# A change to a kernel

A Trainium2 kernel in Tile. Each change is traced through the code before it is run; then its result is given, and at the end why.

## The inputs

From the reference program:

~~~python
D_MODEL = 1024
BATCH = 1
SEQ = 1024
DEPTH = 1
N_MIXERS = 4
QBLOCK = 128
NORM_EPS = 1e-6
NEG_BIG = -1e30
F32 = jnp.float32
DA_HEADS = 8
DA_HEAD_DIM = 64
DA_IN_WIDTH = 3 * DA_HEADS * 2 * DA_HEAD_DIM
NSA_HEADS = 16
NSA_KV_GROUPS = 2
NSA_HEAD_DIM = 64
NSA_QBLOCK = 64
CMP_BLOCK = 32
CMP_STRIDE = 16
CMP_HIDDEN = 256
SEL_BLOCK = 64
N_SELECT = 8
WINDOW = 512
NSA_IN_WIDTH = NSA_HEADS * NSA_HEAD_DIM + 6 * NSA_KV_GROUPS * NSA_HEAD_DIM + 3 * NSA_HEADS
GDN_HEADS = 8
GDN_HEAD_DIM = 128
GDN_CHUNK = 64
GDN_IN_WIDTH = 4 * GDN_HEADS * GDN_HEAD_DIM + 2 * GDN_HEADS
CONV_WIDTH = 4
LRU_WIDTH = D_MODEL
LRU_BLOCKS = 4
LRU_C = 8.0
N_GROUPS = 4
EXPERTS_PER_GROUP = 4
N_EXPERTS = N_GROUPS * EXPERTS_PER_GROUP
TOP_K_IN_GROUP = 2
D_EXPERT = 512
kernel_name = 'hybrid_interleaved_diffattn_nsa_gdn_rglru_hmoe'
~~~

The reference program's inputs, by name, type and shape:

~~~text
x: float32 [1, 1024, 1024]
norm_mix: float32 [1, 1024]
norm_ffn: float32 [1, 1024]
da_w_in: float32 [1, 1024, 3072]
da_q_norm: float32 [1, 64]
da_k_norm: float32 [1, 64]
da_lambda_q1: float32 [1, 64]
da_lambda_k1: float32 [1, 64]
da_lambda_q2: float32 [1, 64]
da_lambda_k2: float32 [1, 64]
da_subln: float32 [1, 128]
da_w_out: float32 [1, 1024, 1024]
nsa_w_in: float32 [0, 1024, 1840]
nsa_q_norm: float32 [0, 64]
nsa_k_norm: float32 [0, 3, 64]
nsa_cmp_pos: float32 [0, 2, 32, 64]
nsa_cmp_w1: float32 [0, 2, 2048, 256]
nsa_cmp_w2: float32 [0, 2, 256, 64]
nsa_w_out: float32 [0, 1024, 1024]
gdn_w_in: float32 [0, 1024, 4112]
gdn_conv_w: float32 [0, 4, 3072]
gdn_a_log: float32 [0, 8]
gdn_dt_bias: float32 [0, 8]
gdn_out_norm: float32 [0, 128]
gdn_w_out: float32 [0, 1024, 1024]
lru_w_in: float32 [0, 1024, 2048]
lru_conv_w: float32 [0, 4, 1024]
lru_conv_b: float32 [0, 1024]
lru_w_a: float32 [0, 4, 256, 256]
lru_b_a: float32 [0, 1024]
lru_w_x: float32 [0, 4, 256, 256]
lru_b_x: float32 [0, 1024]
lru_lambda: float32 [0, 1024]
lru_w_out: float32 [0, 1024, 1024]
moe_w_group: float32 [1, 1024, 4]
moe_b_group: float32 [1, 4]
moe_w_router: float32 [1, 1024, 16]
moe_b_router: float32 [1, 16]
moe_w_gate: float32 [1, 16, 1024, 512]
moe_w_up: float32 [1, 16, 1024, 512]
moe_w_down: float32 [1, 16, 512, 1024]
~~~

## The kernel

This version passes the check below. Parts that the changes do not touch are left out, as marked.

~~~python
from contextlib import ExitStack
import concourse.bass as bass
import concourse.tile as tile
from concourse import mybir
from concourse._compat import with_exitstack
F32 = mybir.dt.float32
F32R = mybir.dt.float32r
BF = mybir.dt.bfloat16
I32 = mybir.dt.int32
AF = mybir.ActivationFunctionType
OP = mybir.AluOpType
AX = mybir.AxisListType
PSUM = bass.MemoryType.PSUM
DRAM = bass.MemoryType.DRAM
T = 1024
D = 1024
H = 8
NT = T // 128
NK = D // 128
LAMBDA_INIT = 0.2
EPS = 1e-6
NE = 16
FE = 512
CAP = 140
REM = CAP - 128
XW = D + NE
RSQRT_MAGIC = 0x5F3759DF
@with_exitstack
def trunk_layer_kernel(ctx, tc, a, out, dbg=None):
    nc = tc.nc
    vec, act, pool, pe, sp = nc.vector, nc.scalar, nc.gpsimd, nc.tensor, nc.sync
    ctx.enter_context(tc.manual_schedule())
    cst = ctx.enter_context(tc.tile_pool(name="cst", bufs=1))
    dram = ctx.enter_context(tc.tile_pool(name="dram", bufs=1, space=DRAM))
    def f(ap):
        return ap.bitcast(F32)
    uid = [0]
    def rsqrt(src, n, pl, tag, eng=None, bufs=2):
        eng = eng or pool
        t = pl.tile([128, 2, n], F32, name="rs_" + tag, bufs=bufs)
        y, u = t[:, 0], t[:, 1]
        eng.tensor_scalar(y.bitcast(I32), src.bitcast(I32), -0.5, float(RSQRT_MAGIC), op0=OP.mult, op1=OP.add)
        for _ in range(3):
            eng.tensor_mul(u, y, y)
            if eng is pool:
                eng.tensor_mul(u, u, src)
                eng.tensor_scalar(u, u, -0.5, 1.5, op0=OP.mult, op1=OP.add)
                eng.tensor_mul(y, y, u)
            else:
                eng.scalar_tensor_tensor(u, u, -0.5, src, op0=OP.mult, op1=OP.mult)
                eng.scalar_tensor_tensor(y, u, 1.5, y, op0=OP.add, op1=OP.mult)
        return y
    ident = cst.tile([128, 128], F32, name="ident")
    pool.memset(ident, 0.0)
    pool.affine_select(ident, ident, pattern=[[1, 128]], compare_op=OP.not_equal, fill=1.0,
                       base=0, channel_multiplier=-1)
    o_dram = dram.tile([H - 2, 128, T], F32, name="o_dram")
    xn_dram = dram.tile([T, XW], F32, name="xn_dram")
    xin = a["x"].rearrange("b (t p) d -> (b t) p d", p=128)
    w_in = a["da_w_in"].rearrange("o (c p) (s h e) -> p (o c) s h e", p=128, s=3, h=H)
    big = ctx.enter_context(tc.tile_pool(name="big", bufs=8))
    wp = ctx.enter_context(tc.tile_pool(name="wp", bufs=11))
    def big_tile(shape, dt, name):
        return big.tile(shape, dt, name=name, tag="b8")
    def w_tile(shape, dt, name):
        return wp.tile(shape, dt, name=name, tag="w")
    rt = ctx.enter_context(tc.tile_pool(name="rt", bufs=1))
    wr = rt.tile([128, NK, 20], F32, name="wr")
    b20 = rt.tile([128, 20], F32, name="b20")
    gcol = rt.tile([128, NK], F32, name="gcol")
    ramp = rt.tile([128, 4], F32, name="ramp")
    before = rt.tile([128, 128], BF, name="before")
    ones = rt.tile([128, 128], BF, name="ones")
    slot1 = rt.tile([128, CAP], BF, name="slot1")
    tokp = rt.tile([128, NT, 4], BF, name="tokp")
    dump = rt.tile([128, 2], F32, name="dump")
    rmask = rt.tile([128, 4], F32, name="rmask")
    thr = rt.tile([128, 8], F32, name="thr")
    rank1 = rt.tile([128, NT, NE], F32, name="rank1")
    cnt1 = rt.tile([128, NE], F32, name="cnt1")
    ia = rt.tile([128, NE, 4], F32, name="ia")
    ir = rt.tile([128, 4, 4], F32, name="ir")
    gidx = rt.tile([128, NE + 4], I32, name="gidx")
    sidx = rt.tile([128, NE + 4], I32, name="sidx")
    nround = rt.tile([128, 1], I32, name="nround")
    def routing_constants():
        with nc.allow_non_contiguous_dma(reason="small vectors"):
            sp.dma_start(gcol, a["norm_ffn"].rearrange("o (c p) -> p (o c)", p=128))
            sp.dma_start(wr[:, :, 0:4], a["moe_w_group"].rearrange("o (c p) g -> p (o c) g", p=128))
            sp.dma_start(wr[:, :, 4:20], a["moe_w_router"].rearrange("o (c p) g -> p (o c) g", p=128))
            for n, lo, k in (("moe_b_group", 0, 4), ("moe_b_router", 4, 16)):
                sp.dma_start(b20[:, lo:lo + k], bass.AP(tensor=a[n].tensor, offset=a[n].offset,
                                                          ap=[[0, 128], [1, k]]))
        pool.tensor_mul(wr, wr, gcol[:, :, None].to_broadcast([128, NK, 20]))
        imp = dict(allow_small_or_imprecise_dtypes=True)
        pool.iota(ramp, pattern=[[-1, 4]], base=4, channel_multiplier=0, **imp)
        pool.iota(thr, pattern=[[CAP, 8]], base=CAP, channel_multiplier=0, **imp)
        pool.iota(slot1, pattern=[[1, CAP]], base=1, channel_multiplier=0, **imp)
        pool.iota(dump[:, 0:1], pattern=[[0, 1]], base=T, channel_multiplier=1, **imp)
        pool.iota(dump[:, 1:2], pattern=[[0, 1]], base=-T, channel_multiplier=-1, **imp)
        pool.memset(ones, 1.0)
        pool.affine_select(before, ones, pattern=[[1, 128]], compare_op=OP.is_gt, fill=0.0,
                           base=0, channel_multiplier=-1)
        pool.memset(rmask, 1.0)
        pool.affine_select(rmask, rmask, pattern=[[-REM, 4]], compare_op=OP.is_ge, fill=0.0,
                           base=0, channel_multiplier=1)
        pool.affine_select(rmask, rmask, pattern=[[REM, 4]], compare_op=OP.is_ge, fill=0.0,
                           base=REM - 1, channel_multiplier=-1)
        pool.iota(tokp[:, :, 0], pattern=[[1, NT]], base=0, channel_multiplier=0, **imp)
        pool.iota(tokp[:, :, 1], pattern=[[0, NT]], base=0, channel_multiplier=1, **imp)
        pool.memset(tokp[:, :, 2:4], 1.0)
        pool.memset(cnt1, 1.0)
    order = [4 * j + b for b in range(4) for j in range(4)]
    def index_masks(t):
        pm = w_tile([128, NE * CAP], BF, "pm")
        def main(e):
            vec.tensor_scalar(pm[:, e * 128:e * 128 + 128], slot1[:, :128], rank1[:, t, e:e + 1], None,
                              op0=OP.is_equal)
        def rem():
            vec.tensor_tensor(pm[:, NE * 128:].rearrange("p (b j s) -> p b j s", b=4, j=4),
                              slot1[:, None, None, 128:].to_broadcast([128, 4, 4, REM]),
                              rank1[:, t].rearrange("p (j b) -> p b j", b=4)[:, :, :, None].to_broadcast([128, 4, 4, REM]),
                              op=OP.is_equal)
        return pm, [lambda: main(order[0]), rem] + [lambda e=e: main(e) for e in order[1:]]
    def index_add(t, pm, ps_pool, tag, first, part=None):
        ps = ps_pool.tile([128, NE + 4, 4], F32, name="ix", tag=tag, bufs=1)
        lo, hi = {None: (0, NE), 0: (0, 1), 1: (1, NE)}[part]
        for e in range(lo, hi):
            pe.matmul(ps[:, e], lhsT=pm[:, e * 128:e * 128 + 128], rhs=tokp[:, t], start=True, stop=True)
        if part != 1:
            for b in range(4):
                m = NE * 128 + b * 4 * REM
                pe.matmul(ps[:4 * REM, NE + b], lhsT=pm[:, m:m + 4 * REM], rhs=tokp[:, t], start=True, stop=True)
        if first:
            vec.tensor_copy(ia, ps[:, :NE])
            vec.tensor_copy(ir[:4 * REM], ps[:4 * REM, NE:])
        else:
            vec.tensor_add(ia[:, lo:hi], ps[:, lo:hi], ia[:, lo:hi])
            if part != 1:
                vec.tensor_add(ir[:4 * REM], ps[:4 * REM, NE:], ir[:4 * REM])
    def gather_index(lo, hi):
        src, p = (ia[:, lo:hi], 128) if hi <= NE else (ir, 4 * REM)
        u = rt.tile([128, NE], F32, name="ixu", bufs=2)[:p, :hi - lo]
        vec.scalar_tensor_tensor(u, src[:p, :, 0], 128.0, src[:p, :, 1], op0=OP.mult, op1=OP.add)
        vec.tensor_copy(gidx[:p, lo:hi], u)
    def scatter_index():
        for p, lo, n, src in ((128, 0, NE, ia), (4 * REM, NE, 4, ir)):
            u = rt.tile([128, 2, NE], F32, name="ixs", bufs=2)
            tok, d = u[:p, 0, :n], u[:p, 1, :n]
            vec.scalar_tensor_tensor(tok, src[:p, :, 0], 128.0, src[:p, :, 1], op0=OP.mult, op1=OP.add)
            vec.tensor_scalar(d, src[:p, :, 2], dump[:p, 1:2], dump[:p, 0:1], op0=OP.mult, op1=OP.add)
            vec.tensor_add(sidx[:p, lo:lo + n], tok, d)
    hT = {}
    es_ps, es_att = ExitStack(), ExitStack()
    if True:
        psS = es_ps.enter_context(tc.tile_pool(name="psS", bufs=2, space=PSUM))
        psQ = es_ps.enter_context(tc.tile_pool(name="psQ", bufs=1, space=PSUM))
        att = es_att.enter_context(tc.tile_pool(name="att", bufs=1))
        bias = att.tile([128, T], F32, name="bias")
        pool.iota(bias, pattern=[[1, T]], base=-(T - 128), channel_multiplier=-1,
                  allow_small_or_imprecise_dtypes=True)
        pool.affine_select(bias, bias, pattern=[[-1, T]], compare_op=OP.is_ge, fill=-1e30,
                           base=T - 128, channel_multiplier=1)
        W = {}
        WC = ((0, 3), (3, 6), (6, 8))
        def load_w(h):
            for j, (c0, c1) in enumerate(WC):
                if j < 2:
                    r = w_tile([128, 3, 384], F32, "wraw")
                else:
                    r = att.tile([128, 2, 384], F32, name="wraw2")
                for c in range(c0, c1):
                    sp.dma_start(r[:, c - c0].rearrange("p (s e) -> p s e", s=3), w_in[:, c, :, h, :])
                W["r", h, j] = r
        def split_w(h, c):
            j = c // 3
            if c % 3 == 0:
                W["H", h, j] = w_tile([128, 3, 384], F32R, "wH")
                W["L", h, j] = w_tile([128, 3, 384], F32R, "wL")
            wh, wl, r = W["H", h, j][:, c % 3], W["L", h, j][:, c % 3], W["r", h, j][:, c % 3]
            g = gm[:, c:c + 1]
            act.activation(wh, r, AF.Copy, scale=g)
            vec.scalar_tensor_tensor(wl, r, g, f(wh), op0=OP.mult, op1=OP.subtract)
        xt, RX = {}, {}
        def load_x(t):
            xt[t] = w_tile([128, D], F32, "xraw")
            sp.dma_start(xt[t], xin[t])
        def norm_x(tiles, eng):
            n = len(tiles)
            ss = att.tile([128, 2], F32, name="ssx", bufs=2)[:, :n]
            for i, t in enumerate(tiles):
                sq = att.tile([128, D], F32, name="sqx", tag="pdT", bufs=2)
                act.activation(sq, xt[t], AF.Square, accum_out=ss[:, i:i + 1])
            eng.tensor_scalar(ss, ss, 1.0 / D, EPS, op0=OP.mult, op1=OP.add)
            r = rsqrt(ss, n, att, f"x{n}", eng, 8)
            for i, t in enumerate(tiles):
                RX[t] = r[:, i:i + 1]
        def transpose_x(t):
            x = xt[t]
            hT[t] = big_tile([128, 2, NK, 128], F32R, "hT")
            both = []
            if t % 2 and t < 4:
                p8 = psS.tile([128, NK, 128], F32, name="tp8", tag="sc")
            for g in range(2):
                ps = p8[:, 4 * g:4 * g + 4] if t % 2 and t < 4 else psQ.tile([128, 4, 128], F32, name="tp", bufs=2)
                for k in range(4):
                    c = 4 * g + k
                    pe.transpose(ps[:, k], x[:, c * 128:(c + 1) * 128], ident)
                both.append((ps, hT[t][:, 0, 4 * g:4 * g + 4], hT[t][:, 1, 4 * g:4 * g + 4]))
            for ps, hh, hl in both:
                act.activation(hh, ps, AF.Copy)
            for ps, hh, hl in both:
                vec.tensor_sub(hl, ps, f(hh))
        gm8 = att.tile([NK, 128], F32, name="gm8")
        sp.dma_start(gm8, a["norm_mix"].rearrange("o (c p) -> (o c) p", p=128))
        gm = att.tile([128, NK], F32, name="gm")
        gq = att.tile([128, 2], F32, name="gq")
        sub08 = cst.tile([128, 1], F32, name="sub08")
        nlam = cst.tile([128, 1], F32, name="nlam")
        AH, AL, KM, VV = {}, {}, {}, {}
        QK, SS = {}, {}
        LEAD = 4
        def qkv(h, t, part):
            if part == 0:
                if h == 0 and t < LEAD and t % 2:
                    qkv.ps = psQ.tile([128, 384], F32, name="qkv", tag="po", bufs=1)
                elif (8 * h + t >= LEAD and (t - LEAD) % NT in (0, 2)):
                    qkv.ps = psS.tile([128, 384], F32, name="qkv", tag="sc")
                else:
                    qkv.ps = psQ.tile([128, 384], F32, name="qkv", tag="qkv", bufs=1)
# ... lines 231 to 235 left out
            if part == 1:
                rs = RX[t]
                if t % 2 == 0:
                    QK[h, t // 2] = att.tile([128, 2, 4, 64], F32, name="qk", bufs=2)
                    SS[h, t // 2] = att.tile([128, 2, 4], F32, name="ssq", bufs=2)
                qk = QK[h, t // 2][:, t % 2]
                act.activation(qk.rearrange("p a b -> p (a b)"), ps[:, :256], AF.Copy, scale=rs)
                v = att.tile([128, 2, 128], F32R, name="vHL", bufs=13)
                vb = att.tile([128, 128], BF, name="vb", bufs=13)
# ... lines 245 to 247 left out
                sq = att.tile([128, 4, 64], F32, name="sqk")
# ... lines 249 to 251 left out
        QN = {}
        def qk_norm(h, p):
            ss = SS.pop((h, p)).rearrange("p a b -> p (a b)")
            pool.tensor_scalar(ss, ss, 1.0 / 64, EPS, op0=OP.mult, op1=OP.add)
            rs = rsqrt(ss, 8, att, "qk").rearrange("p (a b) -> p a b", a=2)
            qk = QK.pop((h, p))
            qn = att.tile([128, 2, 4, 2, 64], F32, name="qn")
            QN[h, p] = qn
            for j in range(2):
                pool.tensor_mul(qn[:, j], qk[:, j][:, :, None, :].to_broadcast([128, 4, 2, 64]),
                                rs[:, j][:, :, None, None].to_broadcast([128, 4, 2, 64]))
        def qk_transpose(h, p):
            qn = QN.pop((h, p))
            if p == 0:
                KM[h] = att.tile([128, 2, T], F32R, name="KM")
            ahp = att.tile([128, 2, 2, 128], F32R, name="AH", bufs=2)
            alp = att.tile([128, 2, 2, 128], F32R, name="AL", bufs=2)
            both = []
            for j in range(2):
                ps = psQ.tile([128, 4, 128], F32, name="tp", bufs=2)
# ... lines 272 to 283 left out
        S, SC, PDT, OU, SM = {}, {}, {}, {}, {}
        def scores(h, t):
# ... lines 286 to 288 left out
            st = [att.tile([128, T], F32, name=f"st{c}", bufs=2 - c) for c in range(2)]
            S[h, t] = st[0]
            if h not in SM:
                SM[h] = att.tile([128, NT, 4], F32, name="sm", bufs=2)
            sm = SM[h][:, t]
            nm = att.tile([128, 2], F32, name="nm", bufs=2)
            tiles = []
            for c in range(2):
                if n == 2 or c == 0:
                    p2 = psS.tile([128, 2, 512], F32, name="sc")
# ... lines 299 to 305 left out
        def biased(h, t, c):
            st, sm, nm, tiles, n, wc, w = SC[h, t]
            sv = st[c][:, :w].rearrange("p (n w) -> p n w", n=n)
            bv = bias[:, T - w:].rearrange("p (n w) -> p n w", n=n)
            vec.tensor_tensor_reduce(sv, tiles[c][:, :n, :wc], bv, -1.0, 3e38, OP.add, OP.min, nm[:, c:c + 1])
        def expo(h, t, c):
            st, sm, nm, tiles, n, wc, w = SC[h, t]
            act.activation(st[c][:, :w], st[c][:, :w], AF.Exp, scale=-1.0, bias=nm[:, c:c + 1],
                           accum_out=sm[:, c:c + 1])
        def combine(h, t):
            st, sm, nm, tiles, n, wc, w = SC.pop((h, t))
            vec.reciprocal(sm[:, 2:3], sm[:, 1:2])
            vec.scalar_tensor_tensor(sm[:, 3:4], sm[:, 0:1], nlam, sm[:, 2:3], op0=OP.mult, op1=OP.mult)
            vec.scalar_tensor_tensor(st[0][:, :w], st[1][:, :w], sm[:, 3:4], st[0][:, :w],
                                     op0=OP.mult, op1=OP.add)
        def pd_transpose(h, t):
            st = S.pop((h, t))
            ph = att.tile([128, NT, 128], F32R, name="pdH", tag="pdT", bufs=2)
            pl = att.tile([128, NT, 128], BF, name="pdL", bufs=2)
            PDT[h, t] = ph, pl
            for g in range(0, t + 1, 4):
                n = min(4, t + 1 - g)
                ps = psQ.tile([128, 4, 128], F32, name="tp", tag="po" if t < 4 else "tp", bufs=1 if t < 4 else 2)
                for k in range(n):
                    pe.transpose(ps[:, k], st[:, (g + k) * 128:(g + k + 1) * 128], ident)
                act.activation(ph[:, g:g + n], ps[:, :n], AF.Copy)
                vec.tensor_sub(pl[:, g:g + n], ps[:, :n], f(ph[:, g:g + n]))
        def pv(h, t):
            if h not in OU:
                OU[h] = {}, att.tile([128, NT], F32, name="sso", bufs=2)
            ou, sso = OU[h]
            if t % 4 == 0:
                ou[t // 4] = att.tile([128, 4, 128], F32, name="ou", bufs=3)
            ph, pl = PDT.pop((h, t))
            ps = psQ.tile([128, 2, 128], F32, name="po", bufs=1)
# ... lines 341 to 353 left out
            sq = att.tile([128, 128], F32, name="sqo")
            act.activation(sq, o, AF.Square, accum_out=sso[:, t:t + 1])
        ON = {}
        def o_norm(h):
            ou, sso = OU[h]
            sm = SM.pop(h)
            e = att.tile([128, 2, NT], F32, name="epso")
            pool.tensor_mul(e[:, 0], sm[:, :, 0], sm[:, :, 0])
            pool.tensor_scalar(e[:, 0], e[:, 0], EPS, None, op0=OP.mult)
            pool.tensor_scalar(e[:, 1], sso, 1.0 / 128, None, op0=OP.mult)
            pool.tensor_add(e[:, 0], e[:, 0], e[:, 1])
            r = rsqrt(e[:, 0], NT, att, "o")
            for g in range(2):
                pool.tensor_mul(ou[g], ou[g], r[:, 4 * g:4 * g + 4, None].to_broadcast([128, 4, 128]))
        def o_transpose(h):
            ou, sso = OU.pop(h)
            oT = att.tile([128, T], F32, name="oT")
            for g in range(2):
                ps = psQ.tile([128, 4, 128], F32, name="tp", bufs=2)
                for k in range(4):
                    pe.transpose(ps[:, k], ou[g][:, k], ident)
                act.activation(oT[:, 512 * g:512 * g + 512], ps.rearrange("p a b -> p (a b)"), AF.Copy,
                               scale=sub08)
            ON[h] = oT
            if h < H - 2:
                sp.dma_start(o_dram[h], oT)
# ... lines 380 to 382 left out
        def load_gain():
            R["gain"] = w_tile([128, D], F32, "gffn")
            g = a["norm_ffn"]
            sp.dma_start(R["gain"], bass.AP(tensor=g.tensor, offset=g.offset, ap=[[0, 128], [1, D]]))
        def load_wout(k):
            wo["r", k] = w_tile([128, 2, 512], F32, "woraw")
            c, d = 2 * (k % 4), 512 * (k // 4)
            sp.dma_start(wo["r", k], w_out[:, c:c + 2, d:d + 512])
        def split_wout(k):
            wo[k] = big_tile([128, 2, 2, 512], F32R, "wo")
            r = wo.pop(("r", k))
            act.activation(wo[k][:, 0], r, AF.Copy)
            vec.tensor_sub(wo[k][:, 1], r, f(wo[k][:, 0]))
        def load_o(t):
            ORAW[t] = att.tile([128, H - 2, 128], F32, name="oraw")
            sp.dma_start(ORAW[t], o_view[:, :H - 2, t * 128:(t + 1) * 128])
        def load_res(t):
            xr[t] = w_tile([128, D], F32, "xres")
            sp.dma_start(xr[t], xin[t])
        def prep_o(t):
            oh = w_tile([128, H, 128], F32R, "oH")
            r = ORAW.pop(t)
            ol = w_tile([128, H, 128], F32R, "oL")
            for dst, src in ((slice(0, H - 2), r), (slice(H - 2, H - 1), ON[H - 2][:, None, t * 128:(t + 1) * 128])):
                act.activation(oh[:, dst], src, AF.Copy)
                vec.tensor_sub(ol[:, dst], src, f(oh[:, dst]))
            ot[t] = oh, ol
        def o_norm1(t):
            ou, sso = OU[H - 1]
            s0 = SM[H - 1][:, t, 0:1]
            e = att.tile([128, 2], F32, name="eps1", bufs=2)
            pool.tensor_mul(e[:, 0:1], s0, s0)
            pool.tensor_scalar(e[:, 0:1], e[:, 0:1], EPS, None, op0=OP.mult)
            pool.tensor_scalar(e[:, 1:2], sso[:, t:t + 1], 1.0 / 128, None, op0=OP.mult)
            pool.tensor_add(e[:, 0:1], e[:, 0:1], e[:, 1:2])
            r = rsqrt(e[:, 0:1], 1, att, "o1")
            o = ou[t // 4][:, t % 4]
            pool.tensor_scalar(o, o, r, None, op0=OP.mult)
        def o_transpose1(t):
            ou, sso = OU[H - 1]
            oh, ol = ot[t]
            ps = psQ.tile([128, 4, 128], F32, name="tp", bufs=2)
            pe.transpose(ps[:, 0], ou[t // 4][:, t % 4], ident)
            act.activation(oh[:, H - 1], ps[:, 0], AF.Copy, scale=sub08)
            vec.scalar_tensor_tensor(ol[:, H - 1], ps[:, 0], sub08, f(oh[:, H - 1]),
                                     op0=OP.mult, op1=OP.subtract)
        def out_proj(t, half, c0=0, c1=NK):
            if c0 == 0:
                if t < 4 or half == 0:
                    out_proj.ps = psQ.tile([128, 512], F32, name="op", tag="qkv", bufs=1)
                else:
                    out_proj.ps = psS.tile([128, 512], F32, name="op", tag="sc")
# ... lines 435 to 443 left out
        R = {}
        def square(t, half=None):
            if t not in R:
                R[t] = w_tile([128, XW], F32, "xn"), rt.tile([128, 2], F32, name="ss2", bufs=2)
            xn, ss = R[t]
            cs, k = (slice(0, D), 0) if half is None else (slice(512 * half, 512 * half + 512), half)
            junk = xn[:, cs] if half is None else R["T", t][0][:, 4:].rearrange("p a b -> p (a b)")
            act.activation(junk, xr[t][:, cs], AF.Square, accum_out=ss[:, k:k + 1])
        def residual(t):
            ot.pop(t)
            x2 = xr[t]
            sp.dma_start(out[t * 128:(t + 1) * 128], x2)
            if t == NT - 1:
                sp.dma_start(out[T:], x2)
                return
            square(t)
            xn, ss = R[t]
            pool.tensor_scalar(ss[:, 0:1], ss[:, 0:1], 1.0 / D, EPS, op0=OP.mult, op1=OP.add)
            R[t] = xn, rsqrt(ss[:, 0:1], 1, rt, "x2")
        def times_gain(t, x, q):
            pool.tensor_mul(R[t][0][:, :D].rearrange("p (c q) -> p c q", q=128)[:, :, q], x[:, :, q],
                            R["gain"].rearrange("p (q c) -> p c q", c=NK)[:, :, q])
        def route_x(t, halves=(0, 1)):
            if 0 in halves:
                if t < 5:
                    xT = att.tile([128, NK, 128], F32, name="x2T", tag="pdT", bufs=2)
                else:
                    xT = w_tile([128, NK, 128], F32, "x2T")
                R["T", t] = xT, psS.tile([128, NK, 128], F32, name="tp8", tag="sc")
            xT, ps = R["T", t]
            for k in range(4 * halves[0], 4 * halves[-1] + 4):
                pe.transpose(ps[:, k], xr[t][:, k * 128:(k + 1) * 128], ident)
            for g in halves:
                act.activation(xT[:, 4 * g:4 * g + 4], ps[:, 4 * g:4 * g + 4], AF.Copy)
        def logits(t, c0=0, c1=NK):
            if c0 == 0:
                R["l", t] = psQ.tile([128, 32], F32, name="lg", tag="tp", bufs=2)
            for c in range(c0, c1):
                pe.matmul(R["l", t][:, :20], lhsT=R["T", t][0][:, c], rhs=wr[:, c], start=(c == 0), stop=(c == NK - 1))
        fill = []
        class Interleaved:
            def __getattr__(self, name):
                def call(*args, **kw):
                    r = getattr(nc.vector, name)(*args, **kw)
                    if fill:
                        fill.pop(0)()
                    return r
                return call
        def flush():
            while fill:
                fill.pop(0)()
        def route(t):
            if t >= 0:
                logits(t)
                route_b(t)
            flush()
        iv = Interleaved()
        def first_of(eq, name):
            w = rt.tile([128, 5], F32, name=name, bufs=2)
            iv.tensor_tensor_reduce(w[:, :4], eq, ramp, 1.0, 0.0, OP.mult, OP.max, w[:, 4:5])
            iv.tensor_scalar(w[:, :4], w[:, :4], w[:, 4:5], None, op0=OP.is_equal)
            return w[:, :4]
        def route_b(t):
# ... lines 507 to 509 left out
            lg = rt.tile([128, 20], F32, name="lg", bufs=2)
# ... lines 511 to 519 left out
            s = rt.tile([128, 8], F32, name="rs", bufs=2)
            e4 = rt.tile([128, 4], F32, name="e4", bufs=2)
            eq = rt.tile([128, 4], F32, name="eq", bufs=2)
            m = rt.tile([128, 4, 4], F32, name="mx4", bufs=2)
            k = rt.tile([128, 4, 4, 4], F32, name="k16", bufs=2)
            o1, o2, l2, c = (k[:, i] for i in range(4))
            sel = rt.tile([128, 4, 4], BF, name="sel", bufs=2)
            rampb = ramp[:, None, :].to_broadcast([128, 4, 4])
            def wide(x):
                return x[:, :, None].to_broadcast([128, 4, 4])
            iv.tensor_reduce(s[:, 0:1], lg[:, :4], axis=AX.X, op=OP.max, negate=True)
            iv.tensor_reduce(m[:, 0], l16, axis=AX.X, op=OP.max)
            act.activation(e4, lg[:, :4], AF.Exp, bias=s[:, 0:1], accum_out=s[:, 1:2])
            iv.tensor_scalar(eq, lg[:, :4], s[:, 0:1], 0.0, op0=OP.add, op1=OP.is_equal)
            iv.tensor_tensor(o1, l16, wide(m[:, 0]), op=OP.is_equal)
            og = first_of(eq, "og")
            iv.tensor_mul(o1, o1, rampb)
            iv.tensor_reduce(m[:, 1], o1, axis=AX.X, op=OP.max)
            iv.tensor_tensor(o1, o1, wide(m[:, 1]), op=OP.is_equal)
            iv.scalar_tensor_tensor(l2, o1, -1e30, l16, op0=OP.mult, op1=OP.add)
            iv.tensor_reduce(m[:, 2], l2, axis=AX.X, op=OP.max)
            iv.tensor_tensor(o2, l2, wide(m[:, 2]), op=OP.is_equal)
            iv.tensor_sub(m[:, 3], m[:, 2], m[:, 0])
            iv.tensor_mul(o2, o2, rampb)
            iv.tensor_tensor_reduce(e4, og, m[:, 3], 1.0, 0.0, OP.mult, OP.add, s[:, 3:4])
            iv.tensor_reduce(m[:, 1], o2, axis=AX.X, op=OP.max)
            act.activation(s[:, 4:5], s[:, 3:4], AF.Exp)
            iv.reciprocal(s[:, 2:3], s[:, 1:2])
# ... lines 548 to 562 left out
        def route_r(t):
            sv = R.pop(t)
            ps = psQ.tile([128, 32], F32, name="rk", tag="tp", bufs=2)
            pe.matmul(ps[:, :16], lhsT=before, rhs=sv, start=True, stop=True)
            pe.matmul(ps[:, 16:], lhsT=ones, rhs=sv, start=True, stop=True)
            r = rt.tile([128, NE], F32, name="rk1", bufs=2)
            vec.tensor_add(r, ps[:, :16], cnt1)
            vec.tensor_mul(rank1[:, t], r, sv)
            vec.tensor_add(cnt1, ps[:, 16:], cnt1)
            R["pm", t], todo = index_masks(t)
            fill.extend(todo)
        def route_i(t, part=None, tag="po"):
            index_add(t, R["pm", t], psQ, tag, t == 0, part)
        def load_params():
            load_params.lqk = lqk = w_tile([128, 4, 64], F32, "lqk")
            with nc.allow_non_contiguous_dma(reason="small vectors"):
                for i, n in enumerate(("da_lambda_q1", "da_lambda_k1", "da_lambda_q2", "da_lambda_k2")):
                    sp.dma_start(lqk[:, i], bass.AP(tensor=a[n].tensor, offset=a[n].offset, ap=[[0, 128], [1, 64]]))
                for i, n in enumerate(("da_q_norm", "da_k_norm")):
                    for s in range(2):
                        sp.dma_start(gq[64 * s:64 * s + 64, i:i + 1], a[n].rearrange("o d -> d o"))
                sp.dma_start(sub08, a["da_subln"].rearrange("o d -> d o"))
        def lambda_and_gains():
            ld = att.tile([128, 2], F32, name="ld")
            lqk = load_params.lqk
            lj = w_tile([128, 64], F32, "lj")
            for i in range(2):
                vec.tensor_tensor_reduce(lj, lqk[:, 2 * i], lqk[:, 2 * i + 1], 1.0, 0.0, OP.mult, OP.add, ld[:, i:i + 1])
            act.activation(ld, ld, AF.Exp)
            vec.scalar_tensor_tensor(nlam, ld[:, 1:2], -LAMBDA_INIT, ld[:, 0:1], op0=OP.add, op1=OP.subtract)
            vec.scalar_tensor_tensor(gq[:, 0:1], gq[:, 0:1], 0.125, gq[:, 1:2], op0=OP.mult, op1=OP.mult)
            vec.tensor_scalar(sub08, sub08, 1.0 - LAMBDA_INIT, None, op0=OP.mult)
# ... lines 595 to 600 left out
        ps = psQ.tile([128, 4, 128], F32, name="tp", bufs=2)
# ... lines 602 to 607 left out
        def on(f_, g, *args):
            if 0 <= g < NT * H:
                f_(g // NT, g % NT, *args)
        def on1(f_, t, *args):
            if 0 <= t < NT:
                f_(t, *args)
        E0, LATE = NT * H - LEAD, 5
        def more_tokens(q):
            if q + 2 < NT:
                transpose_x(q + 2)
                for tiles in {0: [(2, 3)], 1: [(4, 5)], 3: [(6, 7)]}.get(q, ()):
                    norm_x(tiles, pool)
                if q + 5 < NT:
                    load_x(q + 5)
        def crossings(g, h, t):
            if g % 2 and 0 <= g + 1 < NT * H:
                qk_transpose((g + 1) // NT, (g + 1) % NT // 2)
            if t == (4 if h < H - 1 else 3) and 0 < h < H:
                o_transpose(h - 1)
        for g in range(-LEAD, E0 + LATE):
            h, t = divmod(g, NT)
            q = g + LEAD
            e = g - E0
            if t == 0 and 0 <= h < H:
                vec.tensor_scalar(bias, bias, 0.5, None, op0=OP.mult)
            on(scores, g)
            on(biased, g, 0)
            if g > 2:
                crossings(g, h, t)
            on(expo, g, 0)
            on(biased, g, 1)
            if e >= 0:
                on1(out_proj, e, 0)
            on(qkv, q, 0)
            on(pd_transpose, g - 1)
            on(expo, g, 1)
            on(combine, g)
            if 0 <= h < H - 1:
                if h == 0:
                    chunks = {0: (0, 1), 1: (2,), 2: (3, 4), 3: (5, 6, 7)}.get(t, ())
                else:
                    chunks = {0: (3,), 1: (4,), 2: (5,), 3: (6, 7)}.get(t, ())
                for c in chunks:
                    split_w(h + 1, c)
            if t >= 5 and 0 <= h < H - 2:
                split_w(h + 2, t - 5)
            if 0 < e + NT < NT:
                c = e + NT - 1
                split_wout(c)
                if c + 4 < NK:
                    load_wout(c + 4)
            if e == -1:
                prep_o(0)
            if e >= 0:
                on1(route_x, e - 1)
                on1(route_i, e - 3)
                on1(route_r, e - 2)
                on1(prep_o, e + 1)
                on1(o_transpose1, e + 1)
                on1(load_o, e + 2)
                on1(load_res, e + 1)
                on1(out_proj, e, 1)
                route(e - 1)
                on1(residual, e)
            if q == 0:
                transpose_x(1)
                norm_x([1], pool)
            if g <= 2:
                crossings(g, h, t)
            on(qkv, q, 1)
            on(pv, g - 1)
            if q == 0:
                more_tokens(q)
            if q % 2 and q < NT * H:
                qk_norm(q // NT, q % NT // 2)
            if t == (1 if h < H - 1 else 0) and 0 < h < H:
                o_norm(h - 1)
            if q > 0:
                more_tokens(q)
            if g == -LEAD:
                load_params()
            if g == -LEAD + 1:
                lambda_and_gains()
                load_w(1)
            if e == -2:
                load_o(0)
            if g == 9:
                routing_constants()
            if t == 3 and 0 <= h < H - 2:
                load_w(h + 2)
            if g == E0 - NT - 1:
                load_gain()
                for c in range(4):
                    load_wout(c)
            if e == -1:
                split_wout(NK - 1)
                o_transpose1(0)
                load_o(1)
                load_res(0)
            on1(o_norm1, g - 1 - NT * (H - 1))
        def late(e):
            out_proj(e, 0, 0, 4)
            route_x(e - 1)
            route_i(e - 3)
            route_r(e - 2)
            flush()
            if e == LATE:
                prep_o(e + 1)
                o_transpose1(e + 1)
                load_o(e + 2)
            if e + 1 < NT:
                load_res(e + 1)
            out_proj(e, 0, 4, NK)
            route(e - 1)
            out_proj(e, 1)
            residual(e)
        def last(start):
            t = NT - 1
            out_proj(t, 0, 0, 4)
            route_x(t - 1)
            route_i(t - 3)
            route_r(t - 2)
            flush()
            out_proj(t, 0, 4, NK)
            start(0)
            route(t - 1)
            start(1)
            out_proj(t, 1, 0, 4)
            route_x(t, (0,))
            square(t, 0)
            xn, ss = R[t]
            pool.tensor_scalar(ss[:, 0:1], ss[:, 0:1], 1.0 / D, EPS, op0=OP.mult, op1=OP.add)
            x2 = xr[t].rearrange("p (q c) -> p c q", c=NK)
            times_gain(t, x2, slice(0, 64))
            start(2)
            route_i(t - 2)
            out_proj(t, 1, 4, NK)
            square(t, 1)
            logits(t, 0, 4)
            route_x(t, (1,))
            logits(t, 4)
            residual(t)
            times_gain(t, x2, slice(64, 128))
            route_r(t - 1)
            iv.scalar_tensor_tensor(ss[:, 1:2], ss[:, 1:2], 1.0 / D, ss[:, 0:1], op0=OP.mult, op1=OP.add)
            R[t] = xn, rsqrt(ss[:, 1:2], 1, rt, "x2", iv)
            start(3)
            route_b(t)
            start(4)
            flush()
            route_i(t - 1)
            route_r(t)
            fill.pop(0)()
            fill.pop(0)()
            route_i(t, 0)
            gather_index(0, 1)
            gather_index(NE, NE + 4)
            start(5)
            flush()
            route_i(t, 1, "qkv")
            gather_index(1, NE)
            scatter_index()
            es_ps.close()
        late(LATE)
        prep_o(LATE + 2)
        o_transpose1(LATE + 2)
        es_att.close()
    wg = a["moe_w_gate"].rearrange("o e (p c) f -> p (o e) c f", p=128)
    wu = a["moe_w_up"].rearrange("o e (p c) f -> p (o e) c f", p=128)
    wd = a["moe_w_down"].rearrange("o e (c p) d -> p (o e) c d", p=128)
    def moe_round(index):
        with ExitStack() as es:
            mo = es.enter_context(tc.tile_pool(name="mo", bufs=1))
            tiles = [(0, 0), (0, 1)]
            for n in range(NE - 1):
                tiles += [(n, 2), (n, 3), (n + 1, 0), (n + 1, 1), (n, 4), (n, 5)]
            tiles[-2:-2] = [(NE - 1, 2), (NE - 1, 3)]
            tiles += [(NE - 1, 4), (NE - 1, 5)]
            LA, NR = 4, 5
            raw, WH, WL, X, Y, HX, XR, YR = {}, {}, {}, {}, {}, {}, {}, {}
            def load(g):
                if g >= len(tiles):
                    return
                n, k = tiles[g]
                e = order[n]
                r = mo.tile([128, 4, 512], F32, name="raw", bufs=5)
                raw[g] = r
                if k < 4:
                    sp.dma_start(r, (wg, wu)[k // 2][:, e, 4 * (k % 2):4 * (k % 2) + 4])
                else:
                    sp.dma_start(r, wd[:, e, :, 512 * (k - 4):512 * (k - 4) + 512])
            def split_h(g):
                if g < len(tiles):
                    WH[g] = big_tile([128, 4, 512], F32R, "mH")
                    act.activation(WH[g], raw[g], AF.Copy)
            def split_l(g):
                if g < len(tiles):
                    for i, eng in enumerate((pool, vec)):
                        split_half(g, i, eng)
            def split_half(g, i, eng):
                if i == 0:
                    WL[g] = mo.tile([128, 4, 512], BF, name="mL", bufs=4)
                cs = slice(2 * i, 2 * i + 2)
                eng.tensor_sub(WL[g][:, cs], raw[g][:, cs], f(WH[g])[:, cs])
            def ahead(g):
                split_h(g + LA + 1)
                split_l(g + LA)
                load(g + LA + 4)
            def gather(n):
                e = order[n]
                x = w_tile([128, XW], F32, "xg")
                pool.indirect_dma_start(out=x, out_offset=None, in_=xn_dram[:, :],
                                        in_offset=bass.IndirectOffsetOnAxis(ap=gidx[:, e:e + 1], axis=0))
                X["g", n] = x
            def gather_rem(b):
                x = w_tile([128, XW], F32, "xgr")
                pool.indirect_dma_start(out=x[:4 * REM], out_offset=None, in_=xn_dram[:, :],
                                        in_offset=bass.IndirectOffsetOnAxis(ap=gidx[:4 * REM, NE + b:NE + b + 1], axis=0))
                X["gr", b] = x
            def xpose_rem(b):
                x = X["gr", b]
                p = ps.tile([128, NK, 4 * REM], F32, name="tp", bufs=2)
                for c in range(NK):
                    pe.transpose(p[:, c], x[:4 * REM, c * 128:(c + 1) * 128], ident[:4 * REM, :4 * REM])
                xr = mo.tile([128, NK, 4 * REM], F32, name="xr")
                act.activation(xr, p, AF.Copy)
                cr = mo.tile([128, 5], F32, name="cr", bufs=2)
                vec.tensor_tensor_reduce(cr[:4 * REM, :4], x[:4 * REM, D + b::4], rmask[:4 * REM], 1.0, 0.0,
                                         OP.mult, OP.add, cr[:4 * REM, 4:5])
                XR[b] = xr, cr
            def xpose(n):
                x = X["g", n]
                xT = mo.tile([128, NK, 2, CAP], F32R, name="xT", bufs=2)
                xb = mo.tile([128, NK, CAP], BF, name="xb", bufs=2)
                tp = []
                for g in range(2):
                    tp.append(ps.tile([128, 4, 128], F32, name="tp", bufs=2))
                    for k in range(4):
                        c = 4 * g + k
                        pe.transpose(tp[g][:, k], x[:, c * 128:(c + 1) * 128], ident)
                def rest():
                    for g in range(2):
                        gs = slice(4 * g, 4 * g + 4)
                        act.activation(xT[:, gs, 0, :128], tp[g], AF.Copy)
                        vec.tensor_sub(xT[:, gs, 1, :128], tp[g], f(xT[:, gs, 0, :128]))
                    b, j = divmod(n, 4)
                    r = XR[b][0][:, :, REM * j:REM * j + REM]
                    act.activation(xT[:, :, 0, 128:], r, AF.Copy)
                    vec.tensor_sub(xT[:, :, 1, 128:], r, f(xT[:, :, 0, 128:]))
                    vec.tensor_copy(xb, f(xT[:, :, 0]))
                    X["T", n] = xT, xb
                return rest
            def products(g, res, rhs, rb, c0, nc_):
                wh, wl = WH.pop(g), WL.pop(g)
                def high(i, c):
                    pe.matmul(res[i // 2][:, i % 2, :2 * CAP], lhsT=wh[:, c - c0, 128 * i:128 * i + 128],
                              rhs=rhs[:, c].rearrange("p a b -> p (a b)"),
                              start=(c == 0), stop=(c == nc_ - 1), skip_group_check=True)
                def low(i, c):
                    pe.matmul(res[i // 2][:, i % 2, :CAP], lhsT=wl[:, c - c0, 128 * i:128 * i + 128], rhs=rb[:, c],
                              start=False, stop=False, skip_group_check=True)
                for j in range(0, 4, 2):
                    for i in range(j, j + 2):
                        for c in range(c0, c0 + 3):
                            high(i, c)
                    for i in range(j, j + 2):
                        for c in range(c0, c0 + 4):
                            low(i, c)
                    for i in range(j, j + 2):
                        high(i, c0 + 3)
            def results():
                return [ps.tile([128, 2, 512], F32, name="gu", bufs=3) for _ in range(2)]
            def sums(res):
                return [p[:, :, :2 * CAP].rearrange("p i (h n) -> p i n h", h=2) for p in res]
            pos, ready = [0], [LA]
            def prepare(g):
                while ready[0] <= g + max(2, int(4.9 - 0.02 * g)):
                    split_l(ready[0])
                    split_h(ready[0] + 1)
                    load(ready[0] + NR)
                    ready[0] += 1
            def half(res, rhs, rb, c0, nc_, behind=None):
                g = pos[0]
                pos[0] += 1
                products(g, res, rhs, rb, c0, nc_)
                if behind:
                    behind()
                prepare(g)
            GT = {}
            def gate(n):
                def silu():
                    GT[n] = []
                    for p in sums(res):
                        gt = mo.tile([128, 2, CAP], F32, name="gt", bufs=2)
                        vec.tensor_reduce(gt, p, axis=AX.X, op=OP.add)
                        act.activation(gt, gt, AF.Silu)
                        GT[n].append(gt)
                xT, xb = X["T", n]
                res = results()
                half(res, xT, xb, 0, NK)
                half(res, xT, xb, 4, NK, silu)
            def up(n, first, second):
                def hidden():
                    if b:
                        b()
                    HX[n] = hx, hb = w_tile([128, 4, 2, CAP], F32R, "hx"), mo.tile([128, 4, CAP], BF, name="hb", bufs=2)
                    for i, p in enumerate(sums(res)):
                        ut = mo.tile([128, 2, CAP], F32, name="ut", bufs=2)
                        qs = slice(2 * i, 2 * i + 2)
                        vec.tensor_reduce(ut, p, axis=AX.X, op=OP.add)
                        vec.tensor_mul(ut, GT[n][i], ut)
                        act.activation(hx[:, qs, 0], ut, AF.Copy)
                        vec.tensor_sub(hx[:, qs, 1], ut, f(hx[:, qs, 0]))
                        vec.tensor_copy(hb[:, qs], f(hx[:, qs, 0]))
                xT, xb = X["T", n]
                res = results()
                a_ = first() if first else None
                half(res, xT, xb, 0, NK, a_)
                b = second() if second else None
                half(res, xT, xb, 4, NK, hidden)
            def down(n, q, first=None):
                def out_():
                    if a_:
                        a_()
                    for i, p in enumerate(sums(res)):
                        vec.tensor_reduce(Y[n][:, 4 * q + 2 * i:4 * q + 2 * i + 2], p, axis=AX.X, op=OP.add)
                if q == 0:
                    Y[n] = w_tile([128, NK, CAP], F32, "yT")
                res = results()
                a_ = first() if first else None
                half(res, *HX[n], 0, 4, out_)
            def finish(n):
                b, j = divmod(n, 4)
                y = Y.pop(n)
                if j == 0:
                    YR[b] = mo.tile([128, NK, 4, REM], F32, name="yr", bufs=2)
                pool.tensor_copy(YR[b][:, :, j], y[:, :, 128:])
                return add(lambda c: y[:, c, :128], 128, order[n], X["g", n][:, D + order[n]:D + order[n] + 1])
            def finish_rem(b):
                yr = YR.pop(b)
                return add(lambda c: yr[:, c].rearrange("p a b -> p (a b)"), 4 * REM, NE + b, XR[b][1][:4 * REM, 4:5])
            def add(part, m, col, cw):
                tp = []
                for g in range(2):
                    tp.append(ps.tile([128, 4, 128], F32, name="tp", bufs=2))
                    for k in range(4):
                        pe.transpose(tp[g][:m, k], part(4 * g + k), ident)
                def rest():
                    yo = w_tile([128, D], F32, "yo")
                    for g in range(2):
                        act.activation(yo[:m, 512 * g:512 * g + 512], tp[g][:m].rearrange("p a b -> p (a b)"), AF.Copy,
                                       scale=cw)
                    pool.indirect_dma_start(out=out[:, :], out_offset=bass.IndirectOffsetOnAxis(ap=sidx[:m, col:col + 1], axis=0),
                                            in_=yo[:m], in_offset=None, compute_op=OP.add)
                return rest
            def start(part):
                if part == 0:
                    split_h(0)
                elif part == 1:
                    split_half(0, 0, pool)
                    split_half(0, 1, pool)
                    load(0 + NR)
                    split_h(1)
                elif part == 2:
                    split_h(2)
                elif part == 3:
                    split_half(1, 0, pool)
                    split_half(1, 1, pool)
                    load(1 + NR)
                    split_h(3)
                    split_h(4)
                    split_half(2, 0, pool)
                elif part == 4:
                    split_half(2, 1, pool)
                    load(2 + NR)
                else:
                    gather(0)
                    gather_rem(0)
            for g in range(NR):
                load(g)
            index(start)
            split_l(3)
            load(3 + NR)
            gather(1)
            ps = es.enter_context(tc.tile_pool(name="psm", bufs=1, space=PSUM))
            xpose_rem(0)
            xpose(0)()
            for g in range(4, LA):
                split_l(g)
                load(g + NR)
                split_h(g + 1)
            def after(n):
                if n % 4 == 1 and n > 1:
                    finish_rem(n // 4 - 1)()
                if n % 4 == 2 and n + 2 < NE:
                    xpose_rem(n // 4 + 1)
            gate(0)
            for n in range(NE - 1):
                up(n, lambda: xpose(n + 1), (lambda: finish(n - 1)) if n else None)
                if n + 2 < NE:
                    gather(n + 2)
                    if n % 4 == 1 and n + 3 < NE:
                        gather_rem((n + 3) // 4)
                gate(n + 1)
                if n == NE - 2:
                    up(NE - 1, None, None)
                down(n, 0)
                after(n)
                down(n, 1)
            n = NE - 1
            down(n, 0, lambda: finish(n - 1))
            down(n, 1)
            finish(n)()
            finish_rem(n // 4)()
    def general_rounds():
        mx = rt.tile([128, 10], F32, name="mx")
        vec.tensor_reduce(mx[:, 0:1], cnt1, axis=AX.X, op=OP.max)
        vec.tensor_scalar(mx[:, 1:9], thr, 1.0, mx[:, 0:1], op0=OP.add, op1=OP.is_lt)
        vec.tensor_reduce(mx[:, 9:10], mx[:, 1:9], axis=AX.X, op=OP.add)
        vec.tensor_copy(nround, mx[:, 9:10])
        n = nc.values_load(nround[0:1, 0:1], min_val=0, max_val=8)
        with tc.For_i(0, n):
            vec.tensor_scalar(rank1, rank1, -float(CAP), None, op0=OP.add)
            moe_round(next_index)
    def next_index(start):
        with tc.tile_pool(name="psi", bufs=1, space=PSUM) as psi:
            for t in range(NT):
                pm, todo = index_masks(t)
                for do in todo:
                    do()
                index_add(t, pm, psi, "ix", t == 0)
        gather_index(0, NE)
        gather_index(NE, NE + 4)
        scatter_index()
        for part in range(6):
            start(part)
    def first_index(start):
        for e in range(LATE + 1, NT - 1):
            late(e)
        last(start)
    moe_round(first_index)
    general_rounds()
_INS = ["x", "norm_mix", "norm_ffn", "da_w_in", "da_q_norm", "da_k_norm", "da_lambda_q1", "da_lambda_k1",
        "da_lambda_q2", "da_lambda_k2", "da_subln", "da_w_out", "moe_w_group", "moe_b_group", "moe_w_router",
        "moe_b_router", "moe_w_gate", "moe_w_up", "moe_w_down"]
def kernel(**inputs):
# ... lines 1054 to 1058 left out
    for name in _INS:
        v = _np.ascontiguousarray(inputs[name])
        arrays[f"in_{name}_dram"] = v
        aps[name] = nc.dram_tensor(f"in_{name}_dram", v.shape, mybir.dt.from_np(v.dtype), kind="ExternalInput").ap()
    out = nc.dram_tensor("out_0_dram", (T + 128, D), F32, kind="ExternalOutput").ap()
# ... lines 1064 to 1068 left out
~~~

## The check

Each version is built for the chip and then run in the instruction-level simulator with its race detector on. The run must end, and the outputs must be finite and agree with the reference within bounds. A version can fail by a data race, a semaphore race, a deadlock, NaN or inf, wrong values, a read of memory that it has not written, or a refusal by the build. The simulator fills memory that was never written with NaN and refuses most reads of bytes that still belong to an earlier tile. Tile gives a tile its slot at its first write; tiles of one tag take their slots in the order in which the code first writes them, while other ready work may be reordered; a deadlock over slots is found when the kernel is built. The race detector takes semaphore waits and drains, with what follows from them, as order. Queue order serves between TensorE's matmuls and transposes, except in the row-tile case below; on another engine it does not order a compute instruction's write after an earlier compute instruction's read, whatever the distance. It also counts as data races, when nothing orders them, two engines on one PSUM bank and 32-partition quadrant, reads included; two matmuls from different row tiles of one tiling mode into one bank and quadrant; and two Pool instructions in which different Q7 cores both read or both write the same 16 partitions, the cores being counted from each operand's start partition. A wait on an engine's compute instruction covers its earlier compute instructions. Most reads of SBUF or PSUM bytes last written under another tensor's name are refused, padding included.

## Change 1, to the kernel above

~~~diff
--- before.py
+++ after.py
@@ -59,7 +59,7 @@
     xin = a["x"].rearrange("b (t p) d -> (b t) p d", p=128)
     w_in = a["da_w_in"].rearrange("o (c p) (s h e) -> p (o c) s h e", p=128, s=3, h=H)
     big = ctx.enter_context(tc.tile_pool(name="big", bufs=8))
-    wp = ctx.enter_context(tc.tile_pool(name="wp", bufs=11))
+    wp = ctx.enter_context(tc.tile_pool(name="wp", bufs=10))
     def big_tile(shape, dt, name):
         return big.tile(shape, dt, name=name, tag="b8")
     def w_tile(shape, dt, name):
@@ -783,7 +783,7 @@
                 tiles += [(n, 2), (n, 3), (n + 1, 0), (n + 1, 1), (n, 4), (n, 5)]
             tiles[-2:-2] = [(NE - 1, 2), (NE - 1, 3)]
             tiles += [(NE - 1, 4), (NE - 1, 5)]
-            LA, NR = 4, 5
+            LA, NR = 5, 5
             raw, WH, WL, X, Y, HX, XR, YR = {}, {}, {}, {}, {}, {}, {}, {}
             def load(g):
                 if g >= len(tiles):
@@ -806,7 +806,7 @@
                         split_half(g, i, eng)
             def split_half(g, i, eng):
                 if i == 0:
-                    WL[g] = mo.tile([128, 4, 512], BF, name="mL", bufs=4)
+                    WL[g] = mo.tile([128, 4, 512], BF, name="mL", bufs=5)
                 cs = slice(2 * i, 2 * i + 2)
                 eng.tensor_sub(WL[g][:, cs], raw[g][:, cs], f(WH[g])[:, cs])
             def ahead(g):
@@ -881,7 +881,7 @@
                 return [p[:, :, :2 * CAP].rearrange("p i (h n) -> p i n h", h=2) for p in res]
             pos, ready = [0], [LA]
             def prepare(g):
-                while ready[0] <= g + max(2, int(4.9 - 0.02 * g)):
+                while ready[0] <= g + max(2, int(5.9 - 0.02 * g)):
                     split_l(ready[0])
                     split_h(ready[0] + 1)
                     load(ready[0] + NR)
~~~

### Trace

1. The diff, hunk by hunk.
- `wp` goes from 11 to 10 slots; every `w_tile` shares tag `"w"`: weight splits, raw weights, x tiles, masks, gathered rows, hidden rows.
- `LA` goes from 4 to 5, which touches `ready = [LA]`, the loop `range(4, LA)` and `ahead`, which has no printed call.
- Tag `"mL"` goes from 4 to 5 slots of [128, 4, 512] BF.
- `prepare` has threshold `int(5.9 - 0.02 * g)` instead of 4.9.
No semaphore, PSUM bank or new name is touched.

2. Space. The largest `w` tile is `wH`, 3*384*4 = 4608 B per partition (`pm`, `hx` and `yT` are 4480). One slot less frees 4608 B for the whole kernel, and the extra `mL` slot costs 4*512*2 = 4096 B. The MoE phase shrinks by 512 B, so no shortage arises.

3. Can the deeper lookahead run out of `mL`? Before `gate(0)`, `start` and `split_l(3)` write WL 0..3, and the loop now runs once, g = 4: `split_l(4)`, `load(9)`, `split_h(5)`. WL 0..4 fill five slots. `prepare(0)` has threshold 5 and ready 5: `split_l(5)` takes WL[0]'s slot, whose last read is in `products(0)`, already written. Trip 1 takes WL[1]'s. The threshold never exceeds g+5, so this holds for every trip.

4. `b8` has 8 slots. `prepare(0)` ends with `split_h(6)`, seven tiles 0..6 of which 0 is finished. `prepare(1)` makes WH[7], the eighth. `prepare(2)` makes WH[8] after `products(0)`. At g = 50 the threshold is 54 and `split_h(55)` needs far fewer than eight live. At the end, `if g < len(tiles)` stops the splits at 95. In `last`, `start(0)` to `start(5)` are unaltered, so the handover from the `wo` tiles is too.

5. `raw` keeps 5 slots. `load(9)` replaces raw[4], whose high half was taken in `start(3)` and whose low half is taken just before the load. In `prepare(0)`, `load(10)` replaces raw[5] after `split_h(5)` and `split_l(5)`. The order closes this one.

6. Now the ten `w` slots during attention. For a middle head take g = 8: h = 1, t = 0, q = 12, so `qkv(1, 4, ...)` is running. Head 1 has `W["H", 1, j]` and `W["L", 1, j]` for j = 0, 1, 2: six tiles. The lines of `qkv` naming them are left out; yet these are the split projection weights of head 1, stored per head, and tokens 4..7 of head 1 are projected at g = 8..11. Their last use is thus at g = 11, t = 3.

7. Head 2 at the same point: `load_w(2)` at g = 3 wrote two `wraw` tiles (the third part is `att`'s `wraw2`). `split_w(h + 2, t - 5)` at g = 5, 6, 7 consumed c = 0, 1, 2, so `wraw` j = 0 is finished, while `wH` and `wL` for j = 0 are live. `wraw` j = 1 still holds c = 3, 4, 5.

8. At g = 8, `chunks = {0: (3,), ...}` calls `split_w(2, 3)`. Since `c % 3 == 0`, it makes a new `wH` and a new `wL`. Live: 6 (head 1) + 2 (head 2, j = 0) + 1 (`wraw` j = 1) + 2 = 11. That was exactly the former pool. With ten slots the activation writing `wh` takes the tenth; `vec.scalar_tensor_tensor(wl, r, g, f(wh), ...)` finds none.

9. Can something earlier free a slot? `wraw` j = 1 is read by this very instruction and again for c = 4 and 5 at g = 9 and 10. Head 2's j = 0 tiles wait for head 2's projections from g = 12. Head 1's tiles wait for token 7 at g = 11. The x tiles ended before g = 8 and do not help, since they are not in the count. `tc.manual_schedule()` is in force, and VectorE is strict FIFO by the Trainium skill's TensorE page, so the blocked vector instruction stops later vector work.

10. Does the projection at g = 11 need that vector work? Between them stand `biased(1, 1, 0)` and `pd_transpose`'s `vec.tensor_sub`, which free the score and `tp` PSUM tiles that TensorE needs on its queue before the projection at g = 11. TensorE cannot get there, so the tile wait is circular. It does not depend on timing.

11. Weighing: the MoE lookahead changes close in steps 3 to 5. The smaller `w` pool lacks one slot at g = 8, a certain cycle that slot allocation meets while the kernel is being built. The one unseen dependence is the use of head 1's weights in `qkv`. The forecast is a deadlock over tag `"w"`.

Verdict before the run: it deadlocks (chance of passing: 4 in 100).

### Result

The version deadlocked.

~~~text
DeadlockException: Deadlock detected!
Tile wL_609 (needed by I-611, InstTensorScalarPtr from kernel.py::183) is waiting for a slot of tag 'w' of pool 'wp' (bufs=10); all of that tag's slots are held by wH_155, wH_163, wH_171, wH_608, wL_156, wL_164, wL_172, wraw_406, wraw_410, xraw_468.
Tile tp_690 (needed by I-691, InstMatmult from kernel.py::273) is waiting for a slot of tag 'tp' (without tag= or offset=, a tile's tag is its name) of pool 'psQ' (bufs=2); all of that tag's slots are held by tp_638, tp_643.
If the tiles on a line above must be live at the same time, raise bufs= for their tag or give some of them another tag.
  line 1064, in kernel: with tile.TileContext(nc) as tc:
~~~

## Trying a fix

The trace names the right tag but the wrong moment. The message's `wL_609` belongs to `split_w(1, 0)` at g = 0. Ten `w` slots hold head 0's six weight tiles, `wH_608`, head 1's `wraw_406` and `wraw_410`, and `xraw_468`, likely token 7. Its transpose comes at g = 1, behind `qk_transpose`, whose `tp_690` waits for `tp_638` and `tp_643`, likely token 6's transposes awaiting blocked vector work. `bufs=10` set this off; eleven tiles are needed, and step 8 counts eleven again at g = 8. A repair must supply one place during attention only: restoring the eleventh `w` slot would also burden the MoE phase, which now carries the fifth `mL`. Raw part j = 1 is live at both peaks; `att` can hold it singly, as it holds `wraw2`.

~~~diff
--- before.py
+++ after.py
@@ -166,8 +166,8 @@
         def load_w(h):
             for j, (c0, c1) in enumerate(WC):
-                if j < 2:
+                if j < 1:
                     r = w_tile([128, 3, 384], F32, "wraw")
                 else:
-                    r = att.tile([128, 2, 384], F32, name="wraw2")
+                    r = att.tile([128, c1 - c0, 384], F32, name=f"wraw{j}")
                 for c in range(c0, c1):
                     sp.dma_start(r[:, c - c0].rearrange("p (s e) -> p s e", s=3), w_in[:, c, :, h, :])
~~~

Both peaks fall to ten. `wraw1` is consumed before `wraw2`, so one buffer suffices. Attention regains the 4608 bytes taken from `wp`; the MoE phase, after `att` closes, stays 512 below the passing kernel. The risk is later ten-slot use: `load_wout(3)` waits for `split_wout(0)`, and `load_res(7)` for `logits(5)`, neither circular. At t = 3 the new weights need two slots, likely freed by the first half of `qkv`. That left-out code is the main doubt; passing is likely. Chance of passing: 86 in 100.

The patched version passed the check.

The patched version runs to its end with the deeper MoE lookahead, `bufs=10` for `wp` and five `mL` slots, though not on a chip. It cures the slot shortage. It gives up the space saved during attention, since `wraw1` takes 4608 B of `att`. The readings of `xraw_468` and the `tp` tiles follow from the printed loop and the tile numbers: after `load_w(1)` the only `load_x` is token 7's, and after `split_w(1, 0)` the next two tiles of tag `tp` in the printed lines are those of `transpose_x(6)`. That head 0's weights are still needed at that point rests on left-out `qkv` lines. No hunk was tested alone.

## Why change 1 failed

The message gives the shortage: all of the tag's slots are held by tiles that are still in use. By the order of the code, the blocked vector instruction stands before token 6's subtractions, whose `tp` tiles TensorE needs before token 7's transpose can release a slot. Before the change, `bufs=11` protected these lines with exactly the eleventh slot that the new `wL` needs. The MoE hunks do not bear on it.

On a chip. The build stops while the instructions are being ordered, so no program exists and nothing reaches a chip.

The trace in hindsight. The forecast was right. Step 8 decided it, naming the right instruction and tag, but at the wrong trip.

Step 11, "lacks one slot at g = 8, a certain cycle that slot allocation meets": the build stops at g = 0. Steps 6 and 9 tried only a middle head, by which time the x tiles had gone.

Step 10, "`pd_transpose`'s `vec.tensor_sub`, which free the score and `tp` PSUM tiles": between g = 9 and 11 it handles t = 0 to 2, whose tag is `po`.

Step 6's use of head 1's weights rested on left-out `qkv` lines. The shortage at g = 8 was never reached by itself: the build stopped before it, and the patched version removes it. The MoE lookahead of steps 3 to 5 ran in the patched version and passed.

To carry over. When a shared tag loses a slot, count its live tiles wherever the code takes new ones, at the start of the loop as well as in its middle, including input tiles that still wait for their last read. A missing slot is a deadlock only if every last access that could release one waits, directly or not, for the blocked instruction, here on the same engine under `tc.manual_schedule()` or through tiles that other engines need from it.
